# A change to a kernel

A Trainium2 kernel in raw Bass. Each change is traced through the code before it is run; then its result is given, and at the end why.

## The inputs

From the reference program:

~~~python
D_MODEL = 1024
BATCH = 1
SEQ = 512
DEPTH = 2
DEC_BATCH = 1
DEC_SEQ = 32
PAST_LEN = 128
CHUNK = 64
N_EVEN = (DEPTH + 1) // 2
N_ODD = DEPTH // 2
EPS = 1e-6
NEG_INF = -1e30
A_WIDTH = D_MODEL // 2
A_CONV = 3
B_HEADS = 8
B_KV_HEADS = 2
B_HEAD_DIM = 64
IDX_HEADS = 8
IDX_DIM = 32
TOPK_MAX = 256
Q_BLOCK = 128
REL_BUCKETS = 32
REL_MAX_DIST = 128
RNN_WIDTH = D_MODEL
RNN_BLOCKS = 8
RNN_BLOCK = RNN_WIDTH // RNN_BLOCKS
C_CONV = 4
RG_C = 8.0
MEM_LEN = 256
X_HEADS = 4
X_HEAD_DIM = D_MODEL // X_HEADS
D_FF = 2816
F_CONV = 3
EVEN_SIZES = (A_WIDTH, A_WIDTH, A_WIDTH, B_HEADS * B_HEAD_DIM, B_KV_HEADS * B_HEAD_DIM,
              B_KV_HEADS * B_HEAD_DIM, IDX_HEADS * IDX_DIM, IDX_DIM, IDX_HEADS)
EVEN_IN = 3 * A_WIDTH + B_HEADS * B_HEAD_DIM + 2 * B_KV_HEADS * B_HEAD_DIM + IDX_HEADS * IDX_DIM + IDX_DIM + IDX_HEADS
EVEN_OUT = A_WIDTH + B_HEADS * B_HEAD_DIM
kernel_name = "hybrid_streaming_conv_dsa_rglru_step"
~~~

The reference program's inputs, by name, type and shape:

~~~text
x_prompt: float32 [1, 512, 1024]
x_sample: float32 [1, 32, 1024]
cache_b_k: float32 [1, 1, 128, 2, 64]
cache_b_v: float32 [1, 1, 128, 2, 64]
cache_b_kidx: float32 [1, 1, 128, 32]
state_a_conv: float32 [1, 1, 2, 512]
state_c_conv: float32 [1, 1, 3, 1024]
state_c_h: float32 [1, 1, 1024]
state_ffn_conv: float32 [2, 1, 2, 2816]
cache_mem_k: float32 [2, 1, 256, 4, 256]
cache_mem_v: float32 [2, 1, 256, 4, 256]
mem_prompt: float32 [1, 256, 1024]
rel_table: float32 [32, 8]
g_mix: float32 [2, 1024]
w_in_even: float32 [1, 1024, 2600]
a_conv_w: float32 [1, 3, 512]
b_q_norm: float32 [1, 64]
b_k_norm: float32 [1, 64]
w_out_even: float32 [1, 1024, 1024]
w_in_odd: float32 [1, 1024, 2048]
c_conv_w: float32 [1, 4, 1024]
c_conv_b: float32 [1, 1024]
c_w_a: float32 [1, 8, 128, 128]
c_b_a: float32 [1, 1024]
c_w_i: float32 [1, 8, 128, 128]
c_b_i: float32 [1, 1024]
c_lambda: float32 [1, 1024]
w_out_odd: float32 [1, 1024, 1024]
g_mem: float32 [2, 1024]
g_x: float32 [2, 1024]
w_xq: float32 [2, 1024, 1024]
w_xk: float32 [2, 1024, 1024]
w_xv: float32 [2, 1024, 1024]
x_q_norm: float32 [2, 256]
x_k_norm: float32 [2, 256]
w_xo: float32 [2, 1024, 1024]
g_ffn: float32 [2, 1024]
w_up: float32 [2, 1024, 5632]
f_conv_w: float32 [2, 3, 2816]
f_conv_b: float32 [2, 2816]
w_down: float32 [2, 2816, 1024]
~~~

## The kernel

This version passes the check below. Parts that the changes do not touch are left out, as marked.

~~~python
import math
from contextlib import ExitStack
import numpy as np
import concourse.bass as bass
from concourse import mybir
P = 128
PROMPT, GAP, SAMPLE = 512, 4, 32
SS = PROMPT
T = SS + SAMPLE
H = T // 2
GS = PROMPT + GAP
TG = GS + SAMPLE
HP = PROMPT // 2
D, KT = 1024, 8
PAST = 128
DEPTH = 2
HEADS, HD, IDX_HEADS, IDX_DIM = 8, 64, 8, 32
XHEADS, MEM = 4, 256
FF_T, HALF_T = 22, 11
# ... lines 20 to 58 left out
C0, T0, COLS = {}, {}, []
_c = _t = 0
for _name, _n, _cols in PHASES:
    C0[_name], T0[_name] = _c, _t
# ... lines 63 to 65 left out
N_CHUNKS, N_EVICTS = _c, _t
# ... lines 67 to 72 left out
def parts(c, cols, halved=False):
# ... lines 74 to 78 left out
BIAS_OFF = {0: 384, 1: 256, 2: 128, 3: 0, 4: 256}
IDX_GROUPS = [(j, half) for j in TOPK_TILES for half in range(2)]
TOPK_ROUNDS = [(j, r) for j in TOPK_TILES for r in range(QTILES[j][4])]
UNITS = [(j, n, t) for j in range(4) for t in range(4) for n in range(2)] + [(4, n, None) for n in range(2)]
PAIRS = len(UNITS) // 2
# ... lines 84 to 91 stand in the diff
THIRD_SLOTS = {2, *(T0[_p] + 2 for _p in ("xq0", "up0a", "xq1", "up1a"))}
FOURTH_SLOTS = {3: 0, T0["up0a"] + 3: 2, T0["up1a"] + 3: 5}
PAR_FIRST = PAR["bq"][0]
XUNITS = [0, 1, 2, 4, 3]
VALUES_AT = [0, 1, 3, 2, 4]
# ... lines 97 to 112 left out
def build(nc, a, o, scratch, bands):
    ctx = ExitStack()
    with ctx:
        def at(name, shape, dt, offset):
            return nc.alloc_sbuf_tensor_at(name, shape, dt, offset=offset)
# ... lines 118 to 122 left out
        def pack(start, limit, items):
            out = []
            for name, shape, dt in items:
                out.append(at(name, shape, dt, start))
                start += size(shape, dt)
            assert start <= limit, (items[0][0], start, limit)
            return out
        tile_b = size([P, T], F32)
        X_AT = 16512
        XHL_AT = X_AT + KT * T * 4
        HHL_AT = XHL_AT + 2 * KT * T * 4
        HALF_B = size([P, HALF_T, T], F32)
        W_AT = HHL_AT + 2 * HALF_B
        C_AT = W_AT + 6 * CHUNK_MAX * 4
        END = 229344
        X = at("X", [P, KT, T], F32, X_AT)
        XH, XL = pack(XHL_AT, HHL_AT, [("XH", [P, KT, T], F32R), ("XL", [P, KT, T], F32R)])
        HH, HL = pack(HHL_AT, W_AT, [("HH", [P, HALF_T, T], F32R), ("HL", [P, HALF_T, T], F32R)])
# ... lines 141 to 149 left out
        M_AT = C_AT + sum(size(s, d) for _, s, d in consts)
        RSTD, PR, CST, CQ, CSTB, RM, RMC, SP, NSP, SPT, HB, GQ, FST, AST, CSTATE, HST, STAT, WARM = pack(C_AT, M_AT, consts)
        IDENT, ONES_D, ONES_X, ONES_B = (CST[:, 128 * i:128 * i + 128] for i in range(4))
        SPREAD, SPREAD_K, MEAN_Q, MEAN_K = CQ[:, 0:128], CQ[:, 128:256], CQ[:, 256:288], CQ[:, 288:320]
        S_AT = M_AT + 4 * 8192
        MK, MV, CK, CV = pack(M_AT, S_AT, [("MK", [P, 8, MEM], F32), ("MV", [P, 2, D], F32), ("CK", [P, 8, MEM], F32),
                                           ("CV", [P, 2, D], F32)])
        MRAW = at("MRAW", [P, 8, MEM], F32, M_AT)
        SQ, SQA, STD = pack(S_AT, END, [("SQ", [P, 2, T], F32), ("SQA", [P, T], F32), ("STD", [P, T], F32)])
        S2 = S_AT + size([P, 2, T], F32) + 2 * tile_b
# ... lines 160 to 163 left out
        EB = at("EB", [P, 8, 512], F32, M_AT + 2 * 8192)
        BT, OH, RT, MSQ = pack(M_AT + 2 * 8192, S_AT, [("BT", [8, 640], F32), ("OH", [32, 640], F32),
                                                       ("RT", [32, 8], F32), ("MSQ", [P, 8, MEM], F32)])
        EBS = at("EBS", [P, 2, PAST + SAMPLE], F32, XHL_AT + 32768)
# ... lines 168 to 171 left out
        QSQ = at("QSQ", [P, 4, T], F32, HHL_AT + HALF_B)
        KSQ, KSA, KST, KRC = pack(HTAIL, HHL_AT + HALF_B, [("KSQ", [P, 2, MEM], F32), ("KSA", [P, 2, MEM], F32),
                                                           ("KST", [P, MEM], F32), ("KRC", [P, MEM], F32)])
        KWB = at("KWB", [P, T], F32, HTAIL + 2208)
        PTS = at("PTS", [P, 2, 2, 4, 4, P], F32, XHL_AT)
        MH = [at("MH0", [P, 8, MEM], F32R, HHL_AT + A_TILES * T * 4), at("MH1", [P, 8, MEM], F32R, M_AT + 2 * 8192)]
# ... lines 178 to 184 stand in the diff
            (f"RA{m}", [P, T], F32) for m in range(3)])
        RA = [ra[:] for ra in RA] + [at(f"RA{3 + 3 * i}", [P, 3, T], F32, (HTAIL, LTAIL)[i])[:, n, :] for i in range(2) for n in range(3)]
# ... lines 187 to 192 stand in the diff
        AX = nc.alloc_psum_tensor("AX", [P, 4, 512], F32)
        PSB = PS[:].rearrange("p s h n -> p (s h) n")
        def score_bank(s, h):
            return PS[:, s % 2, h, :] if s else AX[:, 2 + h, :]
        def query_mean_at(u):
            return 2 if u % 4 == 3 else 0
        def cross_out(s):
# ... lines 200 to 206 stand in the diff
            return tiles[:, 0:8, SS:T].rearrange("p (h d) q -> p d h q", d=2)
        def banks(t, slot):
            if isinstance(t, int) and t in THIRD_SLOTS:
                return AX[:, 2:4, :]
            if isinstance(t, int) and t in FOURTH_SLOTS:
                return AX[:, 0:2, :]
            return PS[:, slot, :, :]
        def sem(name):
            return ctx.enter_context(nc.semaphore(name))
        raw_landed = [sem("raw_landed0"), sem("raw_landed1")]
        hi_done, lo_done, chunk_done, evicted = sem("hi_done"), sem("lo_done"), sem("chunk_done"), sem("evicted")
        cq_landed = sem("cq_landed")
        par_landed, cst_landed, bias_in_landed = sem("par_landed"), sem("cst_landed"), sem("bias_in_landed")
        x_landed = [sem(f"x_landed{i}") for i in range(KT // 2)]
        mem_landed, kv_landed, cache_landed, out_stored = sem("mem_landed"), sem("kv_landed"), sem("cache_landed"), sem("out_stored")
        band_out, band_in, sample_band_in = sem("band_out"), sem("band_in"), sem("sample_band_in")
        v_step = sem("v_step")
        xh_ready, xl_ready, sq_ready, sq_summed = sem("xh_ready"), sem("xl_ready"), sem("sq_ready"), sem("sq_summed")
        warm_in, warm_out, par_rest_landed = sem("warm_in"), sem("warm_out"), sem("par_rest_landed")
        ssq_done, std_ready, std_read = sem("ssq_done"), sem("std_ready"), sem("std_read")
        q_sq, q_mm, q_std, q_spread, q_out = sem("q_sq"), sem("q_mm"), sem("q_std"), sem("q_spread"), sem("q_out")
        value_out = sem("value_out")
        mk_sq, mk_sum, mk_mm, mk_std, mk_read, mk_out = (sem("mk_sq"), sem("mk_sum"), sem("mk_mm"), sem("mk_std"),
                                                         sem("mk_read"), sem("mk_out"))
        hn_sq, hn_sum, hn_mm, hn_std, hn_out = sem("hn_sq"), sem("hn_sum"), sem("hn_mm"), sem("hn_std"), sem("hn_out")
        msq_ready, msum_ready, mssq_mm, mstd_ready = sem("msq_ready"), sem("msum_ready"), sem("mssq_mm"), sem("mstd_ready")
        rmt_done, rmc_ready, mh_ready, ml_ready = sem("rmt_done"), sem("rmc_ready"), sem("mh_ready"), sem("ml_ready")
        band_mm, band_vec, ki_ready, wt_done, wq_ready = sem("band_mm"), sem("band_vec"), sem("ki_ready"), sem("wt_done"), sem("wq_ready")
        vt_mm, vt_ready, idx_mm, relu_done, idx_sum = sem("vt_mm"), sem("vt_ready"), sem("idx_mm"), sem("relu_done"), sem("idx_sum")
        r2_ready, yc_tap = sem("r2_ready"), sem("yc_tap")
        mb_ready, yc_ready, yh_even, yl_even = sem("mb_ready"), sem("yc_ready"), sem("yh_even"), sem("yl_even")
        qk_done, lg_ready, exp_done, p_ready = sem("qk_done"), sem("lg_ready"), sem("exp_done"), sem("p_ready")
# ... lines 239 to 245 stand in the diff
        rxh, rxl, gates_read = sem("rxh"), sem("rxl"), sem("gates_read")
        ig_used, decay_ready, root_ready, scanned, last_kept = sem("ig_used"), sem("decay_ready"), sem("root_ready"), sem("scanned"), sem("last_kept")
        gelu2, ry, ryh, ryl = sem("gelu2"), sem("ry"), sem("ryh"), sem("ryl")
        k1_sq, k1_sum, k1_mm, k1_std, k1_out = sem("k1_sq"), sem("k1_sum"), sem("k1_mm"), sem("k1_std"), sem("k1_out")
        def par(name, i=0, n=1):
            if isinstance(i, int):
                return PR[:, PAR[name][0] + i:PAR[name][0] + i + n]
            return PR[:, bass.ds(i + PAR[name][0], n)]
# ... lines 254 to 264 left out
        def _(sp):
            def load(c, src, cols, parity):
                if not isinstance(c, int) or c >= 2:
                    sp.wait_ge(lo_done, c * 2 - 2)
                sp.dma_start(WRAW[parity][:, 0:cols], src).then_inc(raw_landed[parity], 16)
            def stream(ph, first=0, last=None):
                c0 = C0[ph] + first
                with sp.Fori(0, ((LEN[ph] if last is None else last) - first) // 2) as i:
                    for k in range(2):
                        load(i * 2 + (c0 + k), a["w_" + ph][i * 2 + (first + k)], COLS[c0 + k], (c0 + k) % 2)
            def store(dst, src):
                sp.dma_start(dst, src).then_inc(out_stored, 16)
                return 1
# ... lines 278 to 290 left out
            sp.dma_start(KTT[:, PROMPT:PROMPT + PAST], a["cache_k"]).then_inc(kv_landed, 16)
            for g in range(4):
                sp.dma_start(KI[32 * g:32 * g + 32, PROMPT:PROMPT + PAST], a["cache_ki"]).then_inc(kv_landed, 16)
# ... lines 294 to 315 left out
            sp.wait_ge(chunk_done, C0["mv0"])
# ... lines 317 to 324 left out
            for l in range(DEPTH):
                if l == 1:
                    for i, cols in enumerate(ODD_COLS):
                        c = C0["odd"] + i
                        kind, m = ODD_WORK[i]
                        src = a["w_mv1"][m] if kind == "value" else a["w_odd"][ODD.index((kind, m)), :, 0:cols]
                        load(c, src, cols, c % 2)
# ... lines 332 to 348 stand in the diff
                for half in "ab":
                    stream(f"up{l}{half}")
                    stream(f"down{l}{half}")
                sp.wait_ge(gb_ready, FF_T * (l + 1))
                n += store(o["f_state"][l], FST[:])
                sp.wait_ge(out_stored, 16 * n)
# ... lines 355 to 360 stand in the diff
            def lo(c, cols, parity, halved=False):
                cuts = parts(None, cols, halved)
                for n, first, last in cuts:
# ... lines 364 to 373 stand in the diff
                    n += 1
                if n == 0:
                    lo(c, COLS[c], c % 2, halved)
                    c += 1
                    continue
# ... lines 379 to 384 left out
        def _(act):
            def hi(c, parity, cols, turn):
                act.wait_ge(raw_landed[parity], turn * 16 + 16)
                if not isinstance(c, int) or c >= 2:
                    act.wait_ge(chunk_done, c - 1)
                cuts = parts(c if isinstance(c, int) else None, cols)
                for _, first, last in cuts:
                    act.activation(WHI[parity][:, first:last], WRAW[parity][:, first:last],
                                   ACT.Copy).then_inc(hi_done, 2 // len(cuts))
            def ahead(c):
                if c + 2 < N_CHUNKS:
                    hi(c + 2, c % 2, COLS[c + 2], (c + 2) // 2)
            def norm_tile(norm, m, k):
# ... lines 398 to 400 left out
                act.activation(XH[:, m, :], X[:, m, :], ACT.Copy, scale=par(g, m + g0)).then_inc(xh_ready, 1)
                act.activation(SQ[:, k, :], X[:, m, :], ACT.Square).then_inc(sq_ready, 1)
            def std_free(use):
                at_ = STD_USES.index(use)
                if at_:
                    act.wait_ge(std_read, at_)
            def std(norm):
                act.wait_ge(ssq_done, norm + 1)
                std_free(("n", norm))
                act.activation(halves(STD[:]), AX[:, 0:2, 0:H], ACT.Sqrt, bias=par("eps")).then_inc(std_ready, 1)
            def head_square(u, src, ready):
                act.wait_ge(evicted, ready)
                if u:
                    act.wait_ge(hn_mm, u)
                act.activation(SQ[:], src, ACT.Square).then_inc(hn_sq, 1)
            def head_std(u):
                act.wait_ge(hn_mm, u + 1)
                std_free(("h", u))
                at_ = query_mean_at(u)
                act.activation(halves(STD[:]), AX[:, at_:at_ + 2, 0:H], ACT.Sqrt, bias=par("eps")).then_inc(hn_std, 1)
# ... lines 421 to 536 left out
            def evict_pt(u):
# ... lines 538 to 543 left out
                if j < 4:
                    src = AX[:, u % 2, 0:kb * P].rearrange("p (k q) -> p k q", q=P)
                    act.activation(PTS[:, j % 2, n, 0:kb, t, :], src, ACT.Copy).then_inc(pt_read, 1)
# ... lines 547 to 551 left out
            def evict_o(j):
# ... lines 553 to 555 left out
                act.activation(HH[:, 4:8, q0:q0 + nq], src, ACT.Copy).then_inc(yh_even, 1)
            for p in range(PAIRS + 4):
# ... lines 558 to 561 left out
                for u in (2 * p, 2 * p + 1):
                    if 2 <= p < PAIRS + 2:
                        evict_pt(u - 4)
                    if p < PAIRS:
# ... lines 566 to 568 left out
                        act.activation(logits(u)[:, 0:nk], logits(u)[:, 0:nk], ACT.Exp, scale=-1.0,
                                       bias=STAT[:, 0, u:u + 1], accum_out=STAT[:, 1, u:u + 1]).then_inc(exp_done, 1)
            for m in range(LEN["out_even"]):
# ... lines 572 to 574 left out
                if m < XHEADS:
                    key_square(m)
                if 1 <= m < XHEADS + 1:
                    key_std(m - 1)
            def cross(l):
                c0, u0, t0 = C0[f"xq{l}"], HN0[f"xq{l}"], T0[f"xq{l}"]
# ... lines 581 to 616 stand in the diff
                    if u < 4:
                        act.activation(HH[:, 2 * u:2 * u + 2, 0:PROMPT], cross_out(s), ACT.Copy).then_inc(xyh, 1)
                    else:
# ... lines 620 to 641 stand in the diff
                ph = f"up{l}{half}"
                c0, t0, f0 = C0[ph], T0[ph], HALF_T * "ab".index(half)
                q0 = FF_T * l + f0
                def tile(f, between, first=False):
                    act.wait_ge(gb_ready, f + (q0 + 1))
                    act.activation(YB[:], GB[:, 4:4 + TG], ACT.Identity, scale=par("f_w", f * 3 + (3 * q0 + 2)),
                                   bias=par("f_b", f + q0)).then_inc(gconv0, 1)
# ... lines 649 to 655 left out
                    act.activation(HH[:, f, :], H32[:], ACT.Copy).then_inc(hh_ready, 1)
# ... lines 657 to 665 left out
            def softplus():
                act.activation(SP[:], par("lam", 0, 8), ACT.Abs).then_inc(lam_a, 1)
                act.wait_ge(lam_a, 1)
                act.activation(SP[:], SP[:], ACT.Exp, scale=-1.0).then_inc(lam_a, 1)
            def odd_layer():
                c0, t0 = C0["odd"], T0["odd"]
                def first_tap(m):
                    act.wait_ge(evicted, t0 + ODD.index(("conv", m)) + 1)
                    act.activation(TB[:], RCV[:, 4:4 + TG], ACT.Identity, scale=par("c_w", 4 * m + 3),
                                   bias=par("c_b", m)).then_inc(rconv0, 1)
                    act.wait_ge(rconv0, 2 * m + 1)
                    act.activation(RCV[:, GS + 1:GS + 4], par("c_hist", 4 * m, 3), ACT.Copy).then_inc(rconv0, 1)
                def conv_high(m):
                    act.wait_ge(rx_ready, m + 1)
                    act.activation(HH[:, m, :], RB[:, m, :], ACT.Copy).then_inc(rxh, 1)
                def gate_tanh(m):
                    act.wait_ge(chunk_done, ODD_C[next(item for item in GATES_BEHIND if GATES_BEHIND[item] == m)] + 1)
                    act.activation(halves(RA[m]), AX[:, 0:2, 0:H], ACT.Tanh, scale=0.5,
                                   bias=HB[:, m:m + 1]).then_inc(gates_read, 1)
                    if m:
                        act.wait_ge(ig_used, m)
                    act.activation(halves(RIG), AX[:, 2:4, 0:H], ACT.Tanh, scale=0.5,
                                   bias=HB[:, 8 + m:9 + m]).then_inc(gates_read, 1)
# ... lines 689 to 709 left out
                def memory_values(ch):
                    act.wait_ge(chunk_done, MVC[1][4 * ch + 3] + 1)
                    for mb in range(2):
                        ins = act.activation(MV[:, mb, 512 * ch:512 * ch + 512], AX[:, 2 + mb, :], ACT.Copy,
                                             scale=RMC[:, mb:mb + 1])
# ... lines 715 to 790 left out
        def _(pe):
# ... lines 792 to 796 left out
            def chunk(c, parity, t, slot, kt, rh, rl, ready=None, base=0, skip=0, halfway=None, behind=None,
# ... lines 798 to 824 left out
                ins.then_inc(chunk_done, 1)
# ... lines 826 to 837 left out
            def mean_square(norm):
                pe.wait_ge(sq_summed, 8 * norm + 8)
                if HN_BEFORE[norm]:
                    pe.wait_ge(hn_std, HN_BEFORE[norm])
# ... lines 842 to 847 stand in the diff
                    pe.wait_ge(hn_std, u)
                at_ = query_mean_at(u)
                if at_:
                    pe.wait_ge(xexp, 4 + 20 * (u // 4))
                for i in range(2):
                    ins = pe.matmul(AX[:, at_ + i, 0:H], ONES_X, SQA[:, i * H:(i + 1) * H], start=True, stop=True)
                ins.then_inc(hn_mm, 1)
# ... lines 855 to 912 left out
            def query_means():
# ... lines 914 to 916 left out
                for i in range(2):
                    cols = slice(i * H, i * H + H)
# ... lines 919 to 1027 left out
            def memory_mean(hd):
# ... lines 1029 to 1031 left out
                pe.matmul(AX[:, hd % 2, 0:MEM], ONES_X, KSA[:, hd % 2, :], start=True, stop=True).then_inc(mk_mm, 1)
# ... lines 1033 to 1037 left out
            def cross(l):
                c0, t0, u0 = C0[f"xq{l}"], T0[f"xq{l}"], HN0[f"xq{l}"]
                norm = READS[f"xq{l}"]
                b = 5 * l
                def scores(s):
                    u = XUNITS[s]
                    if s == 0 and l:
                        pe.wait_ge(xyl, b)
                    if s in (1, 2):
# ... lines 1047 to 1061 stand in the diff
                    ins.then_inc(xs_done, 1)
                def turn(s):
                    px = (PX0, PX1)[s % 2]
# ... lines 1065 to 1070 stand in the diff
                        for mb in range(2):
                            if XUNITS[s] < 4:
                                ins = pe.transpose(AX[:, mb, P * i:P * i + P], px[:, i, P * mb:P * mb + P], IDENT)
# ... lines 1074 to 1104 stand in the diff
                    if first == 0:
                        pe.wait_ge(lo_done, c * 2 + 2)
                        pe.wait_ge(evicted, t - 1)
                    for k in range(first, last):
# ... lines 1109 to 1114 left out
                    if last == KT:
                        ins.then_inc(chunk_done, 1)
                for m in range(8):
                    chunk(c0 + m, (c0 + m) % 2, t0 + m, (t0 + m) % 2, KT, XH, XL, xl_ready if m == 0 else None, 8 * norm)
                    if m == 0:
                        mean_square(norm)
                    if m in (2, 4, 6):
                        head_mean(u0 + m // 2 - 1)
# ... lines 1123 to 1139 stand in the diff
                values(2)
                out_part(0, 0, 4)
                values(4)
                out_part(0, 4, 6)
# ... lines 1144 to 1147 left out
            def odd_layer():
# ... lines 1149 to 1158 left out
                def key_mean(p):
# ... lines 1160 to 1162 left out
                    pe.matmul(odd_key_mean(p), ONES_X, SQA[:, 0:512], start=True, stop=True).then_inc(k1_mm, 1)
# ... lines 1164 to 1195 left out
        def _(dve):
            steps = Steps()
            def link(ins):
                ins.then_inc(v_step, 1)
                dve.wait_ge(v_step, steps.next())
# ... lines 1201 to 1232 left out
            def head_rstd(u, cols):
                dve.wait_ge(hn_std, u + 1)
                dve.reciprocal(SQA[:, 0:cols], STD[:, 0:cols]).then_inc(std_read, 1)
                dve.wait_ge(std_read, STD_USES.index(("h", u)) + 1)
# ... lines 1237 to 1301 left out
            for u in range(5):
# ... lines 1303 to 1306 left out
                if u == 0:
                    dve.wait_ge(wt_done, 1)
                    scale = float(IDX_HEADS * IDX_DIM) ** -0.5
# ... lines 1310 to 1417 left out
            for p in range(PAIRS + 4):
                if p in (3, VALUE_TURNS):
                    memory_values(int(p > 3))
                for u in (2 * p, 2 * p + 1):
                    if u < len(UNITS):
                        j, n, t = UNITS[u]
                        nk, b0 = QTILES[j][3], BIAS_OFF[j]
                        bias = EB[:, 4 * n + t, b0:b0 + nk] if j < 4 else EBS[:, n, :]
# ... lines 1426 to 1433 left out
                if p in TILE_END:
# ... lines 1435 to 1438 left out
                    dve.tensor_tensor(HL[:, 4:8, q0:q0 + nq], src, HHf[:, 4:8, q0:q0 + nq], ALU.subtract).then_inc(yl_even, 1)
# ... lines 1440 to 1448 left out
            def residual(ph, behind=None):
                c0, t0, norm = C0[ph], T0[ph], FEEDS.get(ph)
                def tile(m, k):
                    dve.wait_ge(chunk_done, m + (c0 + 1))
                    dve.tensor_tensor(halves(X[:, m, :]), PS[:, (t0 + k) % 2, :, 0:H], halves(X[:, m, :]), ALU.add).then_inc(evicted, 1)
# ... lines 1454 to 1468 left out
            for m in range(LEN["out_even"]):
                dve.wait_ge(chunk_done, C0["out_even"] + m + 1)
# ... lines 1471 to 1474 left out
                if m < XHEADS:
                    key_sum(m)
                if 2 <= m < XHEADS + 2:
                    key_head(m - 2)
# ... lines 1479 to 1484 stand in the diff
                                                       SQA[:], ALU.mult, ALU.mult)
                    ins.then_inc(hn_out, 1)
# ... lines 1487 to 1492 stand in the diff
                    dve.wait_ge(xexp, 4 * (b + s) + 4)
                    if XUNITS[s] == 4:
                        link(dve.reciprocal(STAT[:, 3, 4 * s:4 * s + 1], STAT[:, 3, 4 * s:4 * s + 1]))
                        dve.tensor_scalar(px[:, 0, :], px[:, 0, :], STAT[:, 3, 4 * s:4 * s + 1], None, ALU.mult).then_inc(xp, 1)
# ... lines 1497 to 1499 left out
                    dve.tensor_tensor(px[0:nq, :, :], px[0:nq, :, :], rs.unsqueeze(2).to_broadcast([nq, 4, MEM]),
                                      ALU.mult).then_inc(xp, 1)
                def maximum(s):
                    nq = P if XUNITS[s] < 4 else SAMPLE
                    dve.wait_ge(xs_done, b + s + 1)
# ... lines 1505 to 1516 stand in the diff
                    if u < 4:
                        dve.tensor_tensor(HL[:, 2 * u:2 * u + 2, 0:PROMPT], cross_out(s), HHf[:, 2 * u:2 * u + 2, 0:PROMPT],
                                          ALU.subtract).then_inc(xyl, 1)
                    else:
                        dve.tensor_tensor(sample_tiles(HL), by_part(cross_out(s)), sample_tiles(HHf),
                                          ALU.subtract).then_inc(xyl, 1)
                for hd in range(XHEADS):
                    evict(c0 + 2 * hd, t0 + 2 * hd, (t0 + 2 * hd) % 2, QX[:, 2 * hd, :])
# ... lines 1525 to 1551 stand in the diff
                ph = f"up{l}{half}"
                c0, t0, f0 = C0[ph], T0[ph], HALF_T * "ab".index(half)
                q0 = FF_T * l + f0
                if half == "a":
                    link(dve.memset(GB[:, 0:4], 0.0))
                    link(dve.memset(GB[:, GS + 4 - GAP:GS + 4], 0.0))
                    rstd(READS[ph])
                def pair(f):
# ... lines 1560 to 1571 left out
                    dve.wait_ge(chunk_done, f * 2 + (c0 + 2))
                    dve.tensor_tensor(halves(H32[:]), banks(f * 2 + (t0 + 1), (t0 + 1) % 2)[:, :, 0:H], halves(H32[:]), ALU.mult).then_inc(evicted, 1)
                    dve.wait_ge(hh_ready, f + (q0 + 1))
                    dve.tensor_tensor(HL[:, f, :], H32[:], HHf[:, f, :], ALU.subtract).then_inc(hl_ready, 1)
# ... lines 1576 to 1767 left out
def kernel(**inputs):
# ... lines 1769 to 1783 left out
    def cols(v):
# ... lines 1785 to 1823 left out
    odd = _chunks(f["w_in_odd"][0], KT)
# ... lines 1825 to 1835 left out
    ins = {k: nc.dram_tensor(f"in_{k}", v.shape, mybir.dt.from_np(v.dtype), kind="ExternalInput").ap()
           for k, v in arrays.items()}
# ... lines 1838 to 1860 left out
~~~

## The check

Each version is built for the chip and then run in the instruction-level simulator with its race detector on. The run must end, and the outputs must be finite and agree with the reference within bounds. A version can fail by a data race, a semaphore race, a deadlock, NaN or inf, wrong values, a read of memory that it has not written, or a refusal by the build. The simulator fills memory that was never written with NaN and refuses most reads of bytes that still belong to an earlier tile.

## Change 1, to the kernel above

~~~diff
--- before.py
+++ after.py
@@ -84,8 +84,8 @@
 KEY_STORES = 5
 VALUE_TURNS = 7
 TILE_END = {8: 0, 11: 1, 15: 2, 19: 3, 20: 4}
-STD_USES = [("n", 0), ("m", 0), ("q", 0), ("n", 1)] + [("h", u) for u in range(4)] + [
-    ("n", 2), ("n", 3), ("k", 0), ("n", 4)] + [("h", u) for u in range(4, 8)] + [("n", 5)]
+STD_USES = [("n", 0), ("m", 0), ("q", 0), ("n", 1)] + [("h", u) for u in range(3)] + [
+    ("n", 2), ("n", 3), ("k", 0), ("n", 4)] + [("h", u) for u in range(4, 7)] + [("n", 5)]
 HN0 = {"xq0": 0, "xq1": 4}
 READS = {"in_even": 0, "xq0": 1, "up0a": 2, "odd": 3, "xq1": 4, "up1a": 5}
 FEEDS = {"out_even": 1, "xo0": 2, "down0b": 3, "out_odd": 4, "xo1": 5}
@@ -178,7 +178,11 @@
         ML = [at("ML0", [P, 8, MEM], F32R, HHL_AT + HALF_B + A_TILES * T * 4), at("ML1", [P, 8, MEM], F32R, M_AT + 3 * 8192)]
         QX = at("QX", [P, 8, T], F32, S2)
         PX0, PX1 = at("PX0", [P, 4, MEM], F32, HTAIL), at("PX1", [P, 4, MEM], F32, LTAIL)
-        PTX = at("PTX", [P, 3, 2, 512], F32, XHL_AT)
+        PTXH, PTXL, PTXS, ROWS = pack(XHL_AT, HHL_AT, [("PTXH", [P, 3, 2, 512], F32R), ("PTXL", [P, 3, 2, 512], F32R),
+                                                       ("PTXS", [P, 256], F32), ("ROWS", [P, 256], F32)])
+        MKH, MKL = at("MKH", [P, 8, MEM], F32R, S2 + KT * T * 4), at("MKL", [P, 8, MEM], F32R, M_AT)
+        QLOW = at("QLOW", [P, 8, T], F32R, S2)
+        HHL = at("HHL", [P, 2, HALF_T, T], F32R, HHL_AT)
         GB, YB, GE, H32 = pack(S2, END, [("GB", [P, 4 + TG], F32), ("YB", [P, TG], F32), ("GE", [P, TG], F32),
                                          ("H32", [P, T], F32)])
         RB, RCV, *RA = pack(S2, END, [("RB", [P, 8, T], F32), ("RCV", [P, 4 + TG], F32)] + [
@@ -187,6 +191,7 @@
         RIG = RA.pop()
         TB = at("TB", [P, TG], F32, S_AT + 2 * MEM * 4)
         RU, RG = at("RU", [P, 8, T], F32, HHL_AT), at("RG", [P, 8, T], F32, HHL_AT + HALF_B)
+        PTXHf, MKHf, HHLf = PTXH[:].bitcast(F32), MKH[:].bitcast(F32), HHL[:].bitcast(F32)
         XHf, HHf, MHf = XH[:].bitcast(F32), HH[:].bitcast(F32), [m[:].bitcast(F32) for m in MH]
         WHIf = [w[:].bitcast(F32) for w in WHI]
         PS = nc.alloc_psum_tensor("PS", [P, 2, 2, 512], F32)
@@ -200,7 +205,15 @@
             if XUNITS[s] == 4:
                 return PS[:, 1, 1, 256:512]
             return AX[:, 2:4, :]
-        SAMPLE_ROWS, SAMPLE_ROWS_OUT = PS[:, 1, 1, 0:256], PTX[:, XUNITS.index(4) % 3, 1, 0:256]
+        SAMPLE_ROWS = PS[:, 1, 1, 0:256]
+        TURN_AT = {0: 0, 1: 1, 2: 2, 4: 0}
+        TURNS_SPLIT = {0: 0, 1: 1, 2: 2, 3: 3, 4: 3}
+        def query_high(tiles, u):
+            return tiles[:, :, 2 * u + 1, 0:PROMPT]
+        def value_split(tiles, pair):
+            return tiles[:, 4 * pair:4 * pair + 4:2, 0:2 * MEM].rearrange("p u (k n) -> p u k n", k=2)
+        def value_pair(pair):
+            return MV[:, :, 512 * pair:512 * pair + 512].rearrange("p k (u n) -> p u k n", u=2)
         def by_part(ap):
             return ap.rearrange("p (d h q) -> p d h q", d=2, h=XHEADS)
         def sample_tiles(tiles):
@@ -239,7 +252,11 @@
         pt_done, pt_read, pv_done = sem("pt_done"), sem("pt_read"), sem("pv_done")
         xs_done, xnm, xexp, xp, xt_done = sem("xs_done"), sem("xnm"), sem("xexp"), sem("xp"), sem("xt_done")
         xt_read, xpv_done, xyh, xyl = sem("xt_read"), sem("xpv_done"), sem("xyh"), sem("xyl")
-        xrow_done, xrow_read = sem("xrow_done"), sem("xrow_read")
+        xrow_done, xrow_read, xt_low = sem("xrow_done"), sem("xrow_read"), sem("xt_low")
+        keys_stored, key_high, key_low = sem("keys_stored"), sem("key_high"), sem("key_low")
+        value_high, value_low = sem("value_high"), sem("value_low")
+        query_rounded, query_gained = sem("query_rounded"), sem("query_gained")
+        query_rest, query_rest_late = sem("query_rest"), sem("query_rest_late")
         gb_ready, gconv0, gconv, gelu_done = sem("gb_ready"), sem("gconv0"), sem("gconv"), sem("gelu_done")
         hh_ready, hl_ready = sem("hh_ready"), sem("hl_ready")
         lam_a, lam_v, rconv0, rx_ready = sem("lam_a"), sem("lam_v"), sem("rconv0"), sem("rx_ready")
@@ -332,17 +349,19 @@
                     stream("out_odd")
                     n += store(o["c_state"], CSTATE[:])
                     n += store(o["h_last"], HST[:])
-                stream(f"xq{l}")
+                stream(f"xq{l}", 0, 2)
+                sp.wait_ge(*((mk_out, 4) if l == 0 else (k1_out, 2)))
+                sp.dma_start(o["mem_k"][l], MK[:]).then_inc(keys_stored, 16)
+                stream(f"xq{l}", 2)
                 sp.wait_ge(*((yl_even, A_TILES + 5) if l == 0 else (chunk_done, C0["out_odd"])))
                 sp.dma_start(CK[:], a["cache_mk"][l]).then_inc(cache_landed, 16)
                 sp.dma_start(CV[:], a["cache_mv"][l]).then_inc(cache_landed, 16)
-                sp.wait_ge(*((mk_out, 4) if l == 0 else (k1_out, 2)))
-                n += store(o["mem_k"][l], MK[:])
                 sp.wait_ge(*((evicted, T0["mv0"] + 2) if l == 0 else (value_out, 2)))
                 n += store(o["mem_v"][l], MV[:])
                 stream(f"xo{l}")
                 if l == 0:
                     sp.wait_ge(out_stored, 16 * n)
+                    sp.wait_ge(keys_stored, 16)
                     sp.wait_ge(xs_done, 5)
                     sp.wait_ge(xpv_done, 5)
                     sp.dma_start(MRAW[:], a["mem"]).then_inc(mem_landed, 16)
@@ -355,6 +374,7 @@
             for m in range(KT):
                 sp.wait_ge(evicted, T0["down1b"] + m + 1)
                 n += store(o["y"][:, m, :], X[:, m, :])
+            sp.wait_ge(keys_stored, 16 * DEPTH)
             sp.wait_ge(out_stored, 16 * n)
         @block.gpsimd
         def _(pool):
@@ -364,10 +384,38 @@
                     pool.wait_ge(hi_done, c * 2 + n)
                     pool.tensor_tensor(WLO[parity][:, first:last], WRAW[parity][:, first:last], WHIf[parity][:, first:last],
                                        ALU.subtract).then_inc(lo_done, 2 // len(cuts))
+            def keys_rest(l, pair):
+                if pair == 0:
+                    pool.wait_ge(keys_stored, 16 * l + 16)
+                pool.wait_ge(key_high, 2 * l + pair + 1)
+                pool.tensor_tensor(MKL[:, 4 * pair:4 * pair + 4, :], MK[:, 4 * pair:4 * pair + 4, :],
+                                   MKHf[:, 4 * pair:4 * pair + 4, :], ALU.subtract).then_inc(key_low, 1)
+            def values_rest(l, pair):
+                pool.wait_ge(value_high, 2 * l + pair + 1)
+                pool.tensor_tensor(value_split(HL, pair), value_pair(pair), value_split(HHf, pair),
+                                   ALU.subtract).then_inc(value_low, 1)
+            def queries_rest(l, u):
+                pool.wait_ge(query_rounded, 4 * l + u + 1)
+                pool.tensor_tensor(QLOW[:, 2 * u:2 * u + 2, 0:PROMPT], QX[:, 2 * u:2 * u + 2, 0:PROMPT], query_high(HHLf, u),
+                                   ALU.subtract).then_inc(query_rest, 1)
+            def cross(l):
+                c0 = C0[f"xq{l}"]
+                for m in range(8):
+                    lo(c0 + m, COLS[c0 + m], (c0 + m) % 2)
+                    if m in (2, 3):
+                        keys_rest(l, m - 2)
+                    if m in (3, 4):
+                        values_rest(l, m - 3)
+                    if m in (5, 7):
+                        queries_rest(l, (m - 5) // 2)
             c = 0
             while c < N_CHUNKS:
+                if c in (C0["xq0"], C0["xq1"]):
+                    cross(int(c == C0["xq1"]))
+                    c += 8
+                    continue
                 halved = c in IN_HALVES
-                stop = min(x for x in (C0["odd"], C0["out_odd"], N_CHUNKS) if x > c)
+                stop = min(x for x in (C0["xq0"], C0["odd"], C0["out_odd"], C0["xq1"], N_CHUNKS) if x > c)
                 pair, n = COLS[c:c + 2], 0
                 while c + 2 * n + 2 <= stop and COLS[c + 2 * n:c + 2 * n + 2] == pair and all(
                         (c + 2 * n + k in IN_HALVES) == halved for k in range(2)):
@@ -581,36 +629,62 @@
                 ahead(c0)
                 std(READS[f"xq{l}"])
                 b = 5 * l
+                for pair in range(2):
+                    if pair == 0:
+                        act.wait_ge(*((mk_out, 4) if l == 0 else (k1_out, 2)))
+                    act.activation(MKH[:, 4 * pair:4 * pair + 4, :], MK[:, 4 * pair:4 * pair + 4, :],
+                                   ACT.Copy).then_inc(key_high, 1)
+                for pair in range(2):
+                    act.wait_ge(chunk_done, c0)
+                    act.activation(value_split(HH, pair), value_pair(pair), ACT.Copy).then_inc(value_high, 1)
+                def query_round(u):
+                    act.wait_ge(hn_out, u0 + u + 1)
+                    act.activation(query_high(HHL, u), QX[:, 2 * u:2 * u + 2, 0:PROMPT], ACT.Copy).then_inc(query_rounded, 1)
+                def query_gain():
+                    act.wait_ge(hn_sq, u0 + 4)
+                    for d in range(2):
+                        ins = act.activation(QX[:, 6 + d, SS:T], QX[:, 6 + d, SS:T], ACT.Copy, scale=par("xq", 2 * l + d))
+                    ins.then_inc(query_gained, 1)
+                def query_round_last():
+                    for d in range(2):
+                        ins = act.activation(HHL[:, d, 7, 0:PROMPT], QX[:, 6 + d, 0:PROMPT], ACT.Copy,
+                                             scale=par("xq", 2 * l + d))
+                    ins.then_inc(query_rounded, 1)
+                def query_root():
+                    act.wait_ge(hn_mm, u0 + 4)
+                    act.activation(STAT[:, 0, 0:4], AX[:, 2, 0:4], ACT.Sqrt, bias=par("eps"))
+                    act.activation(STAT[96:128, 0, 4:5], AX[96:128, 2, 4:5], ACT.Sqrt, bias=par("eps")[96:128, :]).then_inc(hn_std, 1)
                 def exponentials(s):
                     nq, px = (P if XUNITS[s] < 4 else SAMPLE), (PX0, PX1)[s % 2]
                     act.wait_ge(xnm, b + s + 1)
                     if s >= 2:
                         act.wait_ge(xt_done, b + s - 1)
                     if XUNITS[s] == 4:
-                        act.activation(px[:, 0, :], score_bank(s, 0)[:, 0:MEM], ACT.Exp, scale=1.0 / 16,
+                        act.activation(px[:, 0, :], score_bank(s, 0)[:, 0:MEM], ACT.Exp, scale=STAT[:, 1, 4:5],
                                        bias=STAT[:, 2, 4 * s:4 * s + 1], accum_out=STAT[:, 3, 4 * s:4 * s + 1]).then_inc(xexp, 4)
                         return
                     for i in range(4):
                         act.activation(px[0:nq, i, :], score_bank(s, i // 2)[0:nq, 256 * (i % 2):256 * (i % 2) + 256],
-                                       ACT.Exp, scale=1.0 / 16, bias=STAT[0:nq, 2, 4 * s + i:4 * s + i + 1],
+                                       ACT.Exp, scale=STAT[:, 1, i:i + 1] if XUNITS[s] == 3 else 1.0 / 16,
+                                       bias=STAT[0:nq, 2, 4 * s + i:4 * s + i + 1],
                                        accum_out=STAT[0:nq, 3, 4 * s + i:4 * s + i + 1]).then_inc(xexp, 1)
-                for hd in range(XHEADS):
-                    if hd < XHEADS - 1:
-                        ahead(c0 + 2 * hd + 1)
+                for hd in range(XHEADS - 1):
+                    ahead(c0 + 2 * hd + 1)
                     head_square(u0 + hd, QX[:, 2 * hd:2 * hd + 2, :], t0 + 2 * hd + 2)
+                    if hd:
+                        query_round(hd - 1)
                     if hd == 2:
                         exponentials(0)
-                    if hd < XHEADS - 1:
-                        ahead(c0 + 2 * hd + 2)
-                        head_std(u0 + hd)
+                    ahead(c0 + 2 * hd + 2)
+                    head_std(u0 + hd)
                 def turned(s):
                     act.wait_ge(xt_done, b + s + 1)
-                    if s >= 3:
-                        act.wait_ge(xpv_done, b + s - 2)
                     if XUNITS[s] < 4:
-                        act.activation(PTX[:, s % 3, :, :], AX[:, 0:2, :], ACT.Copy).then_inc(xt_read, 1)
+                        if s == 4:
+                            act.wait_ge(xpv_done, b + 1)
+                        act.activation(PTXH[:, TURN_AT[s], :, :], AX[:, 0:2, :], ACT.Copy).then_inc(xt_read, 1)
                     else:
-                        act.activation(PTX[:, s % 3, 0, 0:256], AX[:, 0, 0:256], ACT.Copy).then_inc(xt_read, 1)
+                        act.activation(PTXS[:], AX[:, 0, 0:256], ACT.Copy).then_inc(xt_read, 1)
                 def high_part(s):
                     u = XUNITS[s]
                     act.wait_ge(xpv_done, b + VALUES_AT.index(s) + 1)
@@ -620,22 +694,26 @@
                         act.activation(sample_tiles(HH), by_part(cross_out(s)), ACT.Copy).then_inc(xyh, 1)
                 def sample_rows():
                     act.wait_ge(xrow_done, l + 1)
-                    act.activation(SAMPLE_ROWS_OUT, SAMPLE_ROWS, ACT.Copy).then_inc(xrow_read, 1)
-                head_std(u0 + XHEADS - 1)
+                    act.activation(ROWS[:], SAMPLE_ROWS, ACT.Copy).then_inc(xrow_read, 1)
+                query_round(2)
+                head_square(u0 + 3, QX[:, 6:8, :], t0 + 8)
+                query_gain()
+                turned(0)
+                query_round_last()
+                query_root()
                 exponentials(1)
-                turned(0)
                 exponentials(2)
+                high_part(0)
                 turned(1)
-                high_part(0)
+                ahead(c0 + 7)
                 exponentials(3)
                 turned(2)
                 exponentials(4)
                 turned(3)
                 high_part(1)
                 sample_rows()
+                high_part(3)
                 turned(4)
-                high_part(3)
-                ahead(c0 + 7)
                 high_part(2)
                 high_part(4)
             def ffn_up(l, half):
@@ -842,6 +920,13 @@
                 for i in range(2):
                     ins = pe.matmul(AX[:, i, 0:H], ONES_D, SQA[:, i * H:(i + 1) * H], start=True, stop=True)
                 ins.then_inc(ssq_done, 1)
+            def query_mean(l):
+                u = HN0[f"xq{l}"] + 3
+                pe.wait_ge(hn_sum, u + 1)
+                pe.wait_ge(xexp, 4 + 20 * l)
+                for i in range(4):
+                    pe.matmul(AX[:, 2, i:i + 1], SQA[:, P * i:P * i + P], ONES_X[:, 0:1], start=True, stop=True)
+                pe.matmul(AX[96:128, 2, 4:5], SQA[:, SS:T], ONES_X[:, 0:1], start=True, stop=True).then_inc(hn_mm, 1)
             def head_mean(u):
                 pe.wait_ge(hn_sum, u + 1)
                 if u:
@@ -1047,15 +1132,21 @@
                         pe.wait_ge(evicted, t0 + 6 + s)
                     if s >= 3:
                         pe.wait_ge(xexp, 4 * (b + s) - 4)
-                    pe.wait_ge(hn_out, u0 + min(u, 3) + 1)
-                    if u == 4:
+                    if u < 4:
+                        pe.wait_ge(query_rest if u < 2 else query_rest_late, 2 * l + u % 2 + 1)
+                        pe.wait_ge(key_low, 2 * l + u // 2 + 1)
+                    else:
+                        pe.wait_ge(hn_out, u0 + 3)
+                        pe.wait_ge(query_gained, l + 1)
                         pe.wait_ge(cache_landed, 32 * (l + 1))
                     for i in range(4):
                         bank, cols = score_bank(s, i // 2), slice(256 * (i % 2), 256 * (i % 2) + 256)
                         for d in range(2):
                             if u < 4:
-                                ins = pe.matmul(bank[:, cols], QX[:, 2 * u + d, P * i:P * i + P], MK[:, 2 * u + d, :],
-                                                start=d == 0, stop=d == 1)
+                                high, low = HHL[:, d, 2 * u + 1, P * i:P * i + P], QLOW[:, 2 * u + d, P * i:P * i + P]
+                                pe.matmul(bank[:, cols], high, MKH[:, 2 * u + d, :], start=d == 0, stop=False)
+                                pe.matmul(bank[:, cols], high, MKL[:, 2 * u + d, :], start=False, stop=False)
+                                ins = pe.matmul(bank[:, cols], low, MKH[:, 2 * u + d, :], start=False, stop=d == 1)
                             else:
                                 ins = pe.matmul(score_bank(s, 0)[32 * i:32 * i + 32, 0:MEM], QX[:, 2 * i + d, SS:T],
                                                 CK[:, 2 * i + d, :], start=d == 0, stop=d == 1)
@@ -1065,6 +1156,7 @@
                     pe.wait_ge(xp, b + s + 1)
                     if s:
                         pe.wait_ge(xt_read, b + s)
+                        pe.wait_ge(xt_low, 4 * l + TURNS_SPLIT[s])
                     else:
                         pe.wait_ge(hn_std, u0 + 3)
                     for i in range(4 if XUNITS[s] < 4 else 1):
@@ -1074,31 +1166,35 @@
                             else:
                                 ins = pe.transpose(AX[:, 0, P * mb:P * mb + P], px[:, 0, P * mb:P * mb + P], IDENT)
                     ins.then_inc(xt_done, 1)
-                def values(s, halves_of=(0, 1)):
+                def values(s):
                     u = XUNITS[s]
                     pe.wait_ge(xt_read, b + s + 1)
                     if s or l:
                         pe.wait_ge(xyl, b + LOW_BEFORE[s])
                     if s == 0:
                         pe.wait_ge(hn_std, u0 + 4)
-                    for d in halves_of:
-                        for mb in range(2):
-                            ins = pe.matmul(cross_out(s)[:, d, :], MV[:, mb, P * (2 * u + d):P * (2 * u + d) + P],
-                                            PTX[:, s % 3, mb, :], start=mb == 0, stop=mb == 1)
-                    if halves_of[-1] == 1:
-                        ins.then_inc(xpv_done, 1)
+                    pe.wait_ge(value_low, 2 * l + u // 2 + 1)
+                    for d in range(2):
+                        for n, (value, turned) in enumerate(((HH, PTXH), (HL, PTXH), (HH, PTXL))):
+                            if n == 2 and d == 0:
+                                pe.wait_ge(xt_low, 4 * l + TURNS_SPLIT[s] + 1)
+                            for mb in range(2):
+                                at_ = MEM * mb + P * d
+                                ins = pe.matmul(cross_out(s)[:, d, :], value[:, 2 * u, at_:at_ + P], turned[:, TURN_AT[s], mb, :],
+                                                start=n == 0 and mb == 0, stop=n == 2 and mb == 1)
+                    ins.then_inc(xpv_done, 1)
                 def sample_values(s):
                     pe.wait_ge(xt_read, b + s + 1)
                     for mb in range(2):
                         for i in range(XHEADS):
                             at_ = P * mb + 32 * i
-                            ins = pe.matmul(SAMPLE_ROWS[32 * i:32 * i + 32, :], PTX[:, s % 3, 0, at_:at_ + 32],
+                            ins = pe.matmul(SAMPLE_ROWS[32 * i:32 * i + 32, :], PTXS[:, at_:at_ + 32],
                                             CV[:, mb, 256 * i:256 * i + 256], start=mb == 0, stop=mb == 1)
                     ins.then_inc(xrow_done, 1)
                 def sample_turn(s):
                     pe.wait_ge(xrow_read, l + 1)
                     for d in range(2):
-                        ins = pe.transpose(cross_out(s)[:, P * d:P * d + P], SAMPLE_ROWS_OUT[:, P * d:P * d + P], IDENT)
+                        ins = pe.transpose(cross_out(s)[:, P * d:P * d + P], ROWS[:, P * d:P * d + P], IDENT)
                     ins.then_inc(xpv_done, 1)
                 def out_part(m, first, last):
                     c, t = C0[f"xo{l}"] + m, T0[f"xo{l}"] + m
@@ -1123,17 +1219,16 @@
                     if m == 5:
                         scores(0)
                 scores(1)
-                head_mean(u0 + 3)
                 turn(0)
+                query_mean(l)
                 scores(2)
                 values(0)
+                scores(3)
                 turn(1)
-                scores(3)
                 scores(4)
                 turn(2)
-                values(1, (0,))
+                values(1)
                 turn(3)
-                values(1, (1,))
                 sample_values(3)
                 turn(4)
                 sample_turn(3)
@@ -1479,6 +1574,7 @@
             def cross(l):
                 c0, t0, u0 = C0[f"xq{l}"], T0[f"xq{l}"], HN0[f"xq{l}"]
                 rstd(READS[f"xq{l}"])
+                dve.memset(STAT[:, 0, 4:5], 1.0)
                 def query_scale(hd):
                     for d in range(2):
                         ins = dve.scalar_tensor_tensor(QX[:, 2 * hd + d, :], QX[:, 2 * hd + d, :], par("xq", 2 * l + d),
@@ -1487,6 +1583,25 @@
                 def query_head(hd):
                     head_rstd(u0 + hd, T)
                     query_scale(hd)
+                def query_rest_of(u):
+                    dve.wait_ge(query_rounded, 4 * l + u + 1)
+                    if u < 3:
+                        dve.tensor_tensor(QLOW[:, 2 * u:2 * u + 2, 0:PROMPT], QX[:, 2 * u:2 * u + 2, 0:PROMPT],
+                                          query_high(HHLf, u), ALU.subtract).then_inc(query_rest_late, 1)
+                        return
+                    for d in range(2):
+                        ins = dve.scalar_tensor_tensor(QLOW[:, 6 + d, 0:PROMPT], QX[:, 6 + d, 0:PROMPT], par("xq", 2 * l + d),
+                                                       HHLf[:, d, 7, 0:PROMPT], ALU.mult, ALU.subtract)
+                    ins.then_inc(query_rest_late, 1)
+                def query_factors():
+                    dve.wait_ge(hn_std, u0 + 4)
+                    link(dve.reciprocal(STAT[:, 1, 0:5], STAT[:, 0, 0:5]))
+                    dve.tensor_scalar(STAT[:, 1, 0:5], STAT[:, 1, 0:5], 1.0 / 16, None, ALU.mult).then_inc(hn_out, 1)
+                    dve.wait_ge(hn_out, u0 + 4)
+                def turned_low(s):
+                    dve.wait_ge(xt_read, b + s + 1)
+                    dve.tensor_tensor(PTXL[:, TURN_AT[s], :, :], AX[:, 0:2, :], PTXHf[:, TURN_AT[s], :, :],
+                                      ALU.subtract).then_inc(xt_low, 1)
                 b = 5 * l
                 def normalise(s):
                     nq, px = (P if XUNITS[s] < 4 else SAMPLE), (PX0, PX1)[s % 2]
@@ -1505,12 +1620,15 @@
                     if XUNITS[s] == 4:
                         nm = STAT[:, 2, 4 * s:4 * s + 1]
                         link(dve.tensor_reduce(nm, score_bank(s, 0)[:, 0:MEM], AXX, ALU.max, negate=True))
-                        dve.tensor_scalar(nm, nm, 1.0 / 16, None, ALU.mult).then_inc(xnm, 1)
+                        dve.tensor_scalar(nm, nm, STAT[:, 1, 4:5], None, ALU.mult).then_inc(xnm, 1)
                         return
                     src = (PS[0:nq, s % 2, :, :] if s else AX[0:nq, 2:4, :]).rearrange("p h (i n) -> p (h i) n", i=2)
                     nm = STAT[0:nq, 2, 4 * s:4 * s + 4]
                     link(dve.tensor_reduce(nm, src, AXX, ALU.max, negate=True))
-                    dve.tensor_scalar(nm, nm, 1.0 / 16, None, ALU.mult).then_inc(xnm, 1)
+                    if XUNITS[s] == 3:
+                        dve.tensor_tensor(nm, nm, STAT[:, 1, 0:4], ALU.mult).then_inc(xnm, 1)
+                    else:
+                        dve.tensor_scalar(nm, nm, 1.0 / 16, None, ALU.mult).then_inc(xnm, 1)
                 def low_part(s):
                     u = XUNITS[s]
                     dve.wait_ge(xyh, b + VALUES_AT.index(s) + 1)
@@ -1525,27 +1643,32 @@
                     if hd == 3:
                         normalise(0)
                         head_rstd(u0 + 2, T)
+                        query_scale(2)
                     elif hd:
                         query_head(hd - 1)
                     evict(c0 + 2 * hd + 1, t0 + 2 * hd + 1, (t0 + 1) % 2, QX[:, 2 * hd + 1, :])
                     if hd == 3:
-                        query_scale(2)
+                        query_rest_of(2)
                     head_sum(u0 + hd, T)
                     if hd == 2:
                         maximum(0)
                 maximum(1)
-                head_rstd(u0 + 3, T)
+                turned_low(0)
+                query_rest_of(3)
+                maximum(2)
+                query_factors()
                 normalise(1)
-                query_scale(3)
-                maximum(2)
                 normalise(2)
+                low_part(0)
+                turned_low(1)
                 maximum(3)
-                low_part(0)
+                maximum(4)
                 normalise(3)
-                maximum(4)
+                turned_low(2)
                 normalise(4)
                 low_part(1)
                 low_part(3)
+                turned_low(4)
                 low_part(2)
                 low_part(4)
             def ffn_up(l, half):
~~~

### Trace

1. Hunks in order.
 - `STD_USES` drops ("h",3) and ("h",7).
 - PTX becomes PTXH, PTXL, PTXS and ROWS. MKH, MKL, QLOW and HHL are added as overlays.
 - `SAMPLE_ROWS`, `TURN_AT`, `TURNS_SPLIT` and the view helpers change.
 - There are eleven new semaphores.
 - SP stores the keys after two xq chunks, on `keys_stored`.
 - Pool gets its own `cross` with the rest subtractions.
 - ACT rounds keys, values and queries, and takes roots into STAT.
 - PE gets `query_mean`, three-term products in `scores` and `values`, and a new order.
 - DVE gets `query_rest_of`, `query_factors`, `turned_low` and a new order.

2. Space. XHL_AT is 16512+17408=33920 and HHL_AT is 68736. The PTX pack is 12288+12288+1024+1024=26624, below 34816. MKH starts at S2+17408 and ends at S2+25600. The RB pack, asserted against END, takes 17408+2208+6528=26144 from S2, so MKH fits. HHL is 2×23936 bytes, exactly HH and HL.

3. Do values and queries collide in HH/HL? `value_split` takes tiles 0,2 or 4,6, columns 0:512. `query_high` takes tile 2u+1 in both halves. `high_part` and `low_part` of unit u overwrite tiles 2u and 2u+1 only, after `xpv_done` for that unit, which PE reaches after that unit's scores and values. Samples use columns 512:544. The tails at HTAIL and LTAIL hold PX0/PX1; KSQ+KSA+KST+KRC=6144 fits a three-tile tail of 6528, so tile 7 appears free of them. The tiles are disjoint.

4. Old readers of HH/HL: ACT waits `chunk_done, c0` before the first value write. Query writes follow on ACT, and Pool writes follow `value_high`. MV for layer 1 is written by ACT before the xq1 chunks. How the chunks ahead of xq1 wait on it is left out, though `chunk_done, c0` lies beyond those chunks.

5. MKL lies on MK. Could Pool destroy MK early? `keys_rest` waits `keys_stored, 16*l+16` and `key_high, 2*l+pair+1`, so both the DMA read and ACT's read have ended. MRAW, at the same address, now waits `keys_stored, 16` and `xs_done, 5`, after the last MKL read. The final SP wait is 32 for two layers.

6. Can SP, Pool and ACT lock on that store? SP loads c0 and c0+1 (needing `lo_done` 2·c0 at most), waits `mk_out, 4` or `k1_out, 2`, both from earlier phases, stores, then loads c0+2. Pool asks for the store only after `lo(c0+2)`. `stream(…,2)` runs (8-2)//2=3 turns with the right offsets. No cycle.

7. First score. PE at m=5 needs `query_rest` 2l+1 and `key_low` 2l+1. Pool reaches `queries_rest(0)` after `lo(c0+5)`, whose high part is ACT's `ahead(c0+3)`. ACT's `query_round(0)` follows `head_square(1)` (evicted t0+4) and `hn_out` u0+1 from DVE `query_head(0)`. Neither needs chunk 6. For `scores(1)`, Pool acts after m=7 and ACT's `query_round(1)` precedes `exponentials(0)`. It resolves.

8. Turn at hd=3. DVE evicts tile 6, runs `normalise(0)`, `head_rstd(u0+2)` and `query_scale(2)` (hn_out u0+3), then evicts tile 7. ACT runs `query_round(2)`, then the square at t0+8. DVE `query_rest_of(2)` waits `query_rounded` 4l+3, issued before the square it needs next. `turned_low(0)` waits `xt_read` b+1, which follows PE `turn(0)`, whose `xp` b+1 is already there. `query_rest_of(3)` needs 4l+4 from `query_round_last`, behind `turned(0)`. `query_factors` needs `query_root`, behind PE `query_mean`, whose `hn_sum` u0+4 is already given. No loop.

9. Counts. hn_mm gets 3+1 and hn_std 3+1 per layer, and hn_out 3+1 with `query_factors`. xexp gets 20 per layer, so `4 + 20*l` is right. query_rest_late reaches 2l+1 for u=2 and 2l+2 for u=3, matching `u % 2 + 1`. std_read loses one on both sides, since neither `head_std` nor `head_rstd` is called for the fourth head.

10. `query_mean` in AX bank 2: `exponentials(0)` has read it (`xexp`), and `values(0)` waits `hn_std, u0+4` before overwriting. Each start clears bits, not data, as the Trainium skill's PSUM page states, so the five one-column results survive. Output 96:128 is a legal column tile. ACT reads only 96:128 in column 4. STAT rows 0:96 of column 4 come from DVE's memset, ordered before `query_root` through `hn_sum`.

11. Arithmetic of unit 3: query times gain is split without its rstd. The factor 1/(16·root) enters as scale per row of block i, and `maximum` multiplies by `STAT[:, 1, 0:4]`. For samples, head 3 sits on rows 96:128 and the others get 1/16. QX columns SS:T of heads 0 to 2 are normalised over T, and QLOW writes only 0:PROMPT. `query_gain` covers head 3, awaited by `query_gained`.

12. Turns. XUNITS puts samples at s=3 and unit 3 at s=4. xt_low rises at s=0,1,2,4. `turn(1..4)` wait 1,2,3,3 and `values` waits 1,2,3,4. `turn(4)` also waits `xt_read` b+4, covering the PTXS read. PTXH slot 0 is reused at s=4 after `xpv_done, b+1`; `turned_low(4)` inherits that through xt_read. The removed wait for s=3 is not missed, since PTXS has a single use per layer.

13. The PE tail is scores(3), turn(1), scores(4), turn(2), values(1), turn(3), sample_values, turn(4), sample_turn, values(2). `scores(3)` waits xexp 4b+8 and `scores(4)` 4b+12, both before `high_part(0)` or not behind it. ACT `high_part(3)` precedes `turned(4)`, and PE `sample_turn` does not need `turned(4)`. DVE `normalise(4)` precedes `low_part(1)`, so `turn(4)` can run. `ahead(c0+7)` needs `lo_done` 2c0+16, already reached. No cycle appears.

14. Accumulation: `scores` starts only on the first product of d=0 and stops at d=1. Two blocks in one bank run one after the other. `values` starts at n=0, mb=0, with column MEM*mb+P*d matching `value_pair`. All operands there are F32R on both sides. Pool's operands are in SBUF with at most three free dimensions.

15. MKH occupies S2+17408 and above at layer 0, where allocations on left-out lines may once have lived. No printed line shows a live one. PTXH over XH is written only after `turn(0)`, beyond chunk 7.

16. Weighing: no certain fault was found. The riskiest new access is Pool's in-place MKL over MK, closed by `pool.wait_ge(keys_stored, 16 * l + 16)` with `key_high`. Residual risk is a race on unseen overlays. The forecast is a pass.

Verdict before the run: it passes the check (chance of passing: 79 in 100).

### Result

The version passed the check. It also gave the right result on a Trainium2 chip.

## Why change 1 passed

A near version failed with a semaphore race:

~~~text
SemaphoreRace: DVE (I-12403) increments semaphore 198:query_rest from 2 to 3 and is not ordered after PE (I-6046)'s wait for it >= 2, which can be met by Pool (I-1111) (incremented it to 2) and also by this update: on hardware the wait may pass after either.
~~~

From that version to this one:

~~~diff
--- before.py
+++ after.py
@@ -256,5 +256,6 @@
         keys_stored, key_high, key_low = sem("keys_stored"), sem("key_high"), sem("key_low")
         value_high, value_low = sem("value_high"), sem("value_low")
-        query_rounded, query_rest, query_gained = sem("query_rounded"), sem("query_rest"), sem("query_gained")
+        query_rounded, query_gained = sem("query_rounded"), sem("query_gained")
+        query_rest, query_rest_late = sem("query_rest"), sem("query_rest_late")
         gb_ready, gconv0, gconv, gelu_done = sem("gb_ready"), sem("gconv0"), sem("gconv"), sem("gelu_done")
         hh_ready, hl_ready = sem("hh_ready"), sem("hl_ready")
@@ -1133,5 +1134,5 @@
                         pe.wait_ge(xexp, 4 * (b + s) - 4)
                     if u < 4:
-                        pe.wait_ge(query_rest, 4 * l + u + 1)
+                        pe.wait_ge(query_rest if u < 2 else query_rest_late, 2 * l + u % 2 + 1)
                         pe.wait_ge(key_low, 2 * l + u // 2 + 1)
                     else:
@@ -1587,10 +1588,10 @@
                     if u < 3:
                         dve.tensor_tensor(QLOW[:, 2 * u:2 * u + 2, 0:PROMPT], QX[:, 2 * u:2 * u + 2, 0:PROMPT],
-                                          query_high(HHLf, u), ALU.subtract).then_inc(query_rest, 1)
+                                          query_high(HHLf, u), ALU.subtract).then_inc(query_rest_late, 1)
                         return
                     for d in range(2):
                         ins = dve.scalar_tensor_tensor(QLOW[:, 6 + d, 0:PROMPT], QX[:, 6 + d, 0:PROMPT], par("xq", 2 * l + d),
                                                        HHLf[:, d, 7, 0:PROMPT], ALU.mult, ALU.subtract)
-                    ins.then_inc(query_rest, 1)
+                    ins.then_inc(query_rest_late, 1)
                 def query_factors():
                     dve.wait_ge(hn_std, u0 + 4)
~~~

The place that could most easily have broken is the handover of the query remainders in `QLOW`, because two engines write them. Pool's `queries_rest` makes units 0 and 1, while DVE's `query_rest_of` makes units 2 and 3.

In the near version both raised `query_rest`, and PE waited `4 * l + u + 1`. DVE's unit 2 update waits only `dve.wait_ge(query_rounded, 4 * l + u + 1)`, that is, ACT's rounding; nothing makes it follow Pool's unit 1 update. So PE's wait for 2, meant for unit 1, had two possible sources. The message names them: Pool (I-1111) raising the count to 2, and DVE (I-12403) raising it to 3. If DVE came first, the count could reach 2 with unit 1's part of `QLOW` unfinished.

This version gives each engine its own semaphore, and PE selects it with `query_rest if u < 2 else query_rest_late`, waiting for `2 * l + u % 2 + 1`. Each layer thus has two Pool increments (1, 2, then 3, 4) and two DVE increments with the same values. Each wait names one engine's count. The rule behind the message: an increment ordered neither after a wait nor after the increments that the wait counts must not be able to meet it. The code then shows which producer each wait needs.

The trace in hindsight. The forecast was right, but no step asked whether Pool and DVE increments could meet the same PE wait. Steps 7 and 9 come nearest: step 7 follows Pool's remainder to PE's wait, and step 9 matches the `query_rest_late` counts to `u % 2 + 1`. Neither states that the split keeps the two producers apart.

Step 1 is false: "There are eleven new semaphores." The printed names are ten: `xt_low`, `keys_stored`, `key_high`, `key_low`, `value_high`, `value_low`, `query_rounded`, `query_gained`, `query_rest`, `query_rest_late`.

Step 3's tail size, step 4's layer 1 wait and step 15's overlay rested on left-out lines. The pass settles them for the checker; the chip run shows only a right result.

To carry over. When a change splits one series of results between two engines, check that each wait on a shared count cannot be met by an increment of the other engine that is ordered neither after the wait nor after the increments it counts; if the producers are unordered, look for a semaphore per producer with counts restarted for each.
